# A change to a kernel

A Trainium2 kernel in raw Bass. Each change is traced through the code before it is run; then its result is given, and at the end why.

## The inputs

From the reference program:

~~~python
D_MODEL = 2048
BATCH = 1
SEQ = 256
DEPTH = 2
MIX_WIDTH = D_MODEL
EPS = 1e-6
LRU_WIDTH = MIX_WIDTH // 2
LRU_BLOCKS = 8
LRU_BLOCK_W = LRU_WIDTH // LRU_BLOCKS
CONV_W = 4
LRU_C = 8.0
MLSTM_WIDTH = MIX_WIDTH // 2
MLSTM_HEADS = 4
MLSTM_DV = MLSTM_WIDTH // MLSTM_HEADS
MLSTM_DK = MLSTM_DV // 2
MLSTM_QK = MLSTM_HEADS * MLSTM_DK
MLSTM_CHUNK = 128
AB_IN = 2 * LRU_WIDTH + 2 * MLSTM_QK + 2 * MLSTM_WIDTH + 2 * MLSTM_HEADS
SB_HEADS = 16
SB_HEAD_DIM = MIX_WIDTH // SB_HEADS
SB_BLOCK = 128
FFN_HIDDEN = ((8 * D_MODEL // 3 + 255) // 256) * 256
kernel_name = "hybrid_rglru_mlstm_stickbreaking_adaln"
_drawn_inputs = setup_inputs
def setup_inputs(seed: int = 0) -> dict:
    key = jax.random.key(seed)
    ks = jax.random.split(key, 24)
    f32 = jnp.float32
    ne, no = (DEPTH + 1) // 2, DEPTH // 2
    def nrm(k, shape, scale):
        return jax.random.normal(k, shape, f32) * scale
    u = jax.random.uniform(ks[13], (ne, LRU_WIDTH), f32, 0.9, 0.999)
    mlstm_gate_b = jnp.stack([nrm(ks[14], (ne, MLSTM_HEADS), 0.1),
                              jax.random.uniform(ks[15], (ne, MLSTM_HEADS), f32, 3.0, 6.0)], axis=1)
    return {
        "x": nrm(ks[0], (BATCH, SEQ, D_MODEL), 1.0),
        "c": nrm(ks[1], (BATCH, D_MODEL), 1.0),
        "ada_w": nrm(ks[2], (DEPTH, 2, D_MODEL, 3 * D_MODEL), 0.5 * D_MODEL ** -0.5),
        "ada_b": nrm(ks[3], (DEPTH, 2, 3 * D_MODEL), 0.02),
        "norm_g": 1.0 + nrm(ks[4], (DEPTH, 2, D_MODEL), 0.02),
        "final_g": 1.0 + nrm(ks[5], (D_MODEL,), 0.02),
        "ffn_w1": nrm(ks[6], (DEPTH, D_MODEL, FFN_HIDDEN), D_MODEL ** -0.5),
        "ffn_w3": nrm(ks[7], (DEPTH, D_MODEL, FFN_HIDDEN), D_MODEL ** -0.5),
        "ffn_w2": nrm(ks[8], (DEPTH, FFN_HIDDEN, D_MODEL), FFN_HIDDEN ** -0.5),
        "ab_w_in": nrm(ks[9], (ne, D_MODEL, AB_IN), D_MODEL ** -0.5),
        "ab_w_out": nrm(ks[10], (ne, MIX_WIDTH, D_MODEL), MIX_WIDTH ** -0.5),
        "lru_conv_w": nrm(ks[11], (ne, CONV_W, LRU_WIDTH), CONV_W ** -0.5),
        "lru_conv_b": nrm(ks[12], (ne, LRU_WIDTH), 0.02),
        "lru_gate_w": nrm(ks[16], (ne, 2, LRU_BLOCKS, LRU_BLOCK_W, LRU_BLOCK_W), LRU_BLOCK_W ** -0.5),
        "lru_gate_b": nrm(ks[17], (ne, 2, LRU_WIDTH), 0.02),
        "lru_lambda": jnp.log(u) - jnp.log1p(-u),
        "mlstm_gate_b": mlstm_gate_b,
        "mlstm_norm_g": 1.0 + nrm(ks[18], (ne, MLSTM_WIDTH), 0.02),
        "sb_w_qkv": nrm(ks[19], (no, D_MODEL, 3 * SB_HEADS * SB_HEAD_DIM), D_MODEL ** -0.5),
        "sb_w_out": nrm(ks[20], (no, SB_HEADS * SB_HEAD_DIM, D_MODEL), (SB_HEADS * SB_HEAD_DIM) ** -0.5),
    }
def setup_inputs(seed=0):
    import zlib
    import numpy as np
    out = dict(_drawn_inputs(seed))
    spreads = {}
    factors = {'norm_g': 4.498,
     'final_g': 7.544,
     'lru_conv_b': 8.0,
     'lru_gate_b': 8.0,
     'mlstm_norm_g': 27.36}
    for name, (base, spread) in spreads.items():
        noise = np.random.default_rng([zlib.crc32(name.encode()), seed]).standard_normal(out[name].shape)
        drawn = base * np.exp(spread * noise) if base else spread * noise
        out[name] = __import__('jax').numpy.asarray(drawn.astype(out[name].dtype))
    for name, factor in factors.items():
        out[name] = (out[name] * factor).astype(out[name].dtype)
    return out
~~~

## The kernel

This version passes the check below. Parts that the changes do not touch are left out, as marked.

~~~python
from contextlib import ExitStack
import concourse.bass as bass
from concourse import mybir
ALU = mybir.AluOpType
ACT = mybir.ActivationFunctionType
AX = mybir.AxisListType
F32 = mybir.dt.float32
F32R = mybir.dt.float32r
P = 128
T = 256
D = 2048
KT = D // P
FFN = 5632
FT = FFN // P
# ... lines 15 to 18 left out
DH = 128
LT = 8
LRU_C = 8.0
GROUPS = [16, 16, 12]
CH = 4
HALF = D // 2
HK = KT // 2
NEVER = -1e30
STRIPS, STRIP = 4, 32
# ... lines 28 to 33 stand in the diff
OUT0 = IN0 + 6
FFN0 = OUT0 + DOWN
IN1 = FFN0 + FFN_BODIES
OUT1 = IN1 + 12
FFN1 = OUT1 + DOWN
BODIES = FFN1 + FFN_BODIES
LAST_UPDATE = [None, OUT0, FFN0 + FFN_BODIES - DOWN, OUT1, BODIES - DOWN]
# ... lines 41 to 45 left out
UPDATES = {"out0": 0, "down0": KT, "out1": KT * 4, "down1": KT * 5}
STORED = {"q": (0, 0, 0, 8, float(DH) ** -0.5), "k": (4, 0, 4, 8, 1.0)}
FULL = ("o", "x_branch", "y_branch")
FULL_UNITS = (2, 2, 2, 2, 2, 3, 1, 2, 1, 2, 2, 2, 1, 1, 1, 1, 1, 2, 2, 2, 2, 2, 2, 2)
# ... lines 50 to 67 left out
FULL_LOADS = 9
def run_stream(eng, body, between):
    def bodies(first, count, kind, pair=0, units=0, q=0, i0=0):
# ... lines 71 to 99 stand in the diff
    between("prologue", None)
    for j in range(6):
        body(IN0 + j, FULL[j // 2], 0, j % 2, 0, 0)
    body(OUT0, "out0", 0, 0, 37, 2, True)
    body(OUT0 + 1, "out0", 0, 1, 38, 2)
    body(OUT0 + 2, "out0", 0, 2, 39, 2)
    body(OUT0 + 3, "out0", 0, 3, 40, 0, last=True)
# ... lines 107 to 109 left out
    body(IN1, "q", 0, 0, 72, 2, True)
# ... lines 111 to 131 left out
def full_units(slot):
    first = EARLY + sum(FULL_UNITS[:slot])
    return range(first, first + FULL_UNITS[slot])
def splits_ahead(n, s, kind, units, raw_start):
    if kind in FULL:
# ... lines 137 to 139 left out
    return units >= 0 or s < 2
def split_next(n, s, raw_start_next):
    if raw_start_next and s >= 2:
        return n + 1, s, True
    return (*split_lead(n, s), False)
def second_width(kind, s, i):
# ... lines 146 to 151 stand in the diff
    return fresh and kind in NORM_OF
def raw_start_next(units, last):
    return last and units >= 0
def bass_trunk(nc, xT, c_row, wts, ada, ada_b, norm_g, wgate, conv, lru_w, lru_b, lam, gate_b, mnorm_g, rows, out):
    with ExitStack() as ctx:
        def sb(name, shape, dt=F32):
            return ctx.enter_context(nc.sbuf_tensor(name, shape, dt))
        def sem(name):
            return ctx.enter_context(nc.semaphore(name))
        ps = ctx.enter_context(nc.psum_tensor("ps", [P, 8, 512], F32))
# ... lines 162 to 164 left out
        hn = sb("hn", [P, KT, 2, T], F32R)
        with nc.sbuf_tensor("mid_space", [P, KT, 2, T], F32) as mid_space:
            pass
        mid = sb("mid", [P, KT, 2, T], F32R)
# ... lines 169 to 177 left out
        work = sb("work", [P, 34, T])
# ... lines 179 to 210 left out
        names = """c_loaded c_spread norm_consts_loaded small_loaded lru_w_loaded stored
            extra_loaded x_squared squares_added start_scaled start_ready start_done qk_summed v_summed v_stored
            high_ready low_ready halves_multiplied chunks_evicted half_added half_stored
# ... lines 214 to 220 stand in the diff
            decay_rows rows_written rows_spread rstd_written gate_cols gate_cols_read m_scores_raw m_weights m_masked m_scored m_products m_floor_ready m_den_abs m_normed
            m_squared m_square_summed m_meansq m_roots m_rstd_rows m_rstd_spread m_gated m_out m_high
            conv_tap conv_ready lru_gates_ready lru_tanh lru_decay lru_a_ready lru_in_gated lru_root_in
# ... lines 224 to 226 left out
        S = {n: sem(n) for n in names}
        x_loaded = [sem(f"x_loaded{q}") for q in range(4)]
        O, X, Y = (work[:, i:i + 8, :] for i in (8, 16, 24))
# ... lines 230 to 235 stand in the diff
        m_weight = flat(work[:, 24:27, :])[:, 0:T + P]
        m_score = flat(work[:, 24:27, :])[:, T + P:2 * (T + P)]
        m_floor = work[:, 27, :]
# ... lines 239 to 243 left out
        s_vtok = flat(work[:, 12:16, :]).rearrange("p (j n) -> p j n", j=2)
        def s_soft(w):
            return flat(work[:, 16 + 3 * w:19 + 3 * w, :]).rearrange("p (h n) -> p h n", h=2)
# ... lines 247 to 253 left out
        head_rstd = flat(mid_space[:, HM:HM + 2, :, :].rearrange("p a b t -> p (a b) t")).rearrange("p (h t) -> p h t", h=HM)
# ... lines 255 to 260 left out
        tokens = flat(work[:, 12:29, :])[:, 0:KT * (T + 1)].rearrange("p (k t) -> p k t", t=T + 1)
        raw_col = lamt[:, 0, 0:2]
        rstd_kept = work[:, 33, :]
        gained = work[:, 12:28, :]
# ... lines 265 to 270 stand in the diff
            return shut_r[:, :].rearrange("p (a t) -> p a t", a=1).to_broadcast([P, 2, P])
        wg = work[:, 30, 0:8 * KT].rearrange("p (k g) -> p k g", g=8)
        extra = flat(work[:, 16:24, :])
        start_squares = work[:, 0:KT, :]
        rstd_full = work[:, 31, :]
        def mod_vec(i, m=slice(0, KT)):
# ... lines 277 to 301 left out
        def _(sp):
# ... lines 303 to 313 left out
            def full_body(n):
                for s in range(CH):
                    sp.wait_ge(S["halves_multiplied"], n * 8 + 2 * s + 2 + CREDIT)
                    sp.dma_start(raw[:, s, :], wts[n * CH + s + CH + KT, :, :]).then_inc(weight_loaded[s], 16)
                    for u in full_units(n * CH + s):
                        ahead = u + FULL_RING
                        if ahead < EARLY + FULL_RINGED + 2:
# ... lines 321 to 327 stand in the diff
                    if units >= 0:
                        held = place_of(s, starts_raw(kind, fresh))
                        if starts_raw(kind, fresh) and held < 2:
                            sp.wait_ge(S["halves_multiplied"], n * 8 + 2 * held + 2 + CREDIT)
                        else:
                            sp.wait_ge(S["low_ready"], n * 8 + 2 * held + 2)
                        chunk = place_of(s, raw_start_next(units, last)) + CH + KT
                        sp.dma_start(raw[:, s, :], wts[bass.ds(n * CH + chunk, 1), :, :].rearrange("a p n -> p (a n)"))\
                          .then_inc(weight_loaded[s], 16)
                    for u in units_at(s, units):
                        sp.wait_ge(S["unit_done"], pair * 2 + u + 1)
                        sp.dma_start(adaw[:, u % 2, :], ada[bass.ds(pair * 2 + u, 1), :, :].rearrange("a p n -> p (a n)"))\
                          .then_inc(ada_loaded[u % 2], 16)
# ... lines 341 to 370 left out
        def _(pool):
# ... lines 372 to 386 left out
            def squares(norm):
                done = 31 * (norm - 1)
                pool.wait_ge(S["variance_ready"], norm)
                pool.wait_ge(S["chunks_evicted"], LAST_UPDATE[norm] * CH + 1 + CREDIT)
                pool.memset(squares_sum, 0.0).then_inc(S["square_step"], 1)
                def squared(m):
                    xm = x[:, bass.ds(m, 1), :].rearrange("p a t -> p (a t)")
                    pool.wait_ge(S["chunks_evicted"], m + LAST_UPDATE[norm] * CH + 1 + CREDIT)
                    pool.wait_ge(S["square_step"], m * 2 + done + 1)
                    pool.tensor_tensor(square, xm, xm, ALU.mult).then_inc(S["square_step"], 1)
# ... lines 397 to 426 left out
        def _(act):
            def split(n, s, skips, h, width=HALF):
# ... lines 429 to 433 left out
                else:
                    act.wait_ge(S["halves_multiplied"], n * 8 + 2 * s + h + 1 - 4 * skips)
                act.activation(whigh[:, (2 * s + h) % 4, 0:width], raw[:, place, h * HALF:h * HALF + width], ACT.Copy)\
                   .then_inc(S["high_ready"], 5 if skips and s == 2 and h == 0 else 1)
            def gained_tile(m):
                act.wait_ge(S["chunks_evicted"], LAST_UPDATE[4] * CH + m + 1 + CREDIT)
                act.activation(gained[:, m, :], x[:, m, :], ACT.Copy, scale=gains[:, 4, m:m + 1]).then_inc(S["gained_ready"], 1)
            def tokens_tile(norm, m):
                if m >= 12:
                    act.wait_ge(S["chunks_evicted"], LAST_UPDATE[norm] * CH + m + 1 + CREDIT)
                act.activation(tokens[:, m, 0:T], x[:, m, :], ACT.Copy, scale=slope[:, m:m + 1]).then_inc(S["tokens_ready"], 1)
            def full_body(n, kind, i):
                for s in range(CH):
# ... lines 447 to 453 left out
                    act.wait_ge(S["halves_multiplied"], n * 8 + 2 * s + 2 + CREDIT)
                    if kind == "o":
                        act.activation(O[:, m, :], chunk, ACT.Tanh, scale=0.5).then_inc(S["chunks_evicted"], 1)
                    elif kind == "x_branch":
                        act.activation(X[:, m, :], chunk, ACT.Copy)
                        act.activation(XC[:, m, :], chunk, ACT.Identity, scale=convw[:, m, 3:4], bias=convw[:, m, 4:5])\
                           .then_inc(S["chunks_evicted"], 1)
                    else:
# ... lines 462 to 468 stand in the diff
                    if last and s == CH - 1:
# ... lines 470 to 477 stand in the diff
                            act.wait_ge(S["slope_ready"], norm + KT)
                            act.wait_ge(S["chunks_evicted"], LAST_UPDATE[norm] * CH + 12 + CREDIT)
                            act.activation(tokens[:, :, T], mod_vec(3 * norm), ACT.Copy).then_inc(S["tokens_ready"], 1)
                        for m in TOKEN_TILES[s][0]:
                            tokens_tile(norm, m)
                    if kind in STORED and not (starts_raw(kind, fresh) and s < 2):
                        first, tiles, number, numbers, factor = STORED[kind]
                        act.wait_ge(S["halves_multiplied"], n * 8 + 2 * s + 2 + CREDIT)
                        dst = work_tile(i * tiles + (first + s))
                        act.activation(dst, ps[:, bank(kind, s), T:2 * T], ACT.Copy, scale=factor)\
                           .then_inc(S["half_stored"], 1)
                    if kind[:2] == "up" and s % 2:
                        act.wait_ge(S["chunks_evicted"], n * CH + s + CREDIT)
                        if starts_raw(kind, fresh) and s == 1:
                            act.activation(work[:, 2, :], work[:, 0, :], ACT.Silu, bias=raw_col[:, 0:1]).then_inc(S["silu_ready"], 1)
                        else:
                            act.activation(work[:, 2 + s // 2, :], work[:, s // 2, :], ACT.Silu).then_inc(S["silu_ready"], 1)
                    if ahead:
                        split(*chunk, 1, second_width(kind, s, i))
                    if raw_start_next(units, last):
                        for m in TOKEN_TILES[s][1]:
                            tokens_tile(norm, m)
                    if kind == "down1short" and last:
                        for part in TOKEN_TILES[s]:
                            for m in part:
                                gained_tile(m)
                    for stage in inner.get(s, ()):
                        between(*stage)
            def norm(i):
                act.wait_ge(S["chunks_evicted"], LAST_UPDATE[i] * CH + KT + CREDIT)
                act.activation(last_square, x[:, KT - 1, :], ACT.Square).then_inc(S["last_squared"], 1)
                act.wait_ge(S["variance_ready"], i + 1)
                act.activation(rstd[:, :], ps[:, 7, 0:2], ACT.Sqrt, scale=1.0 / D, bias=epsb[:, 0:1]).then_inc(S["std_ready"], 1)
# ... lines 511 to 518 left out
            def between(name, c):
                if name == "start":
                    act.sem_inc(S["high_ready"], OUT0 * 8)
                elif name == "norm":
                    norm(c)
                elif name == "prologue":
# ... lines 525 to 528 left out
                    for b in range(4):
                        act.wait_ge(S["c_spread"], b + 1)
                        act.activation(cact[:, b * 512:b * 512 + 512], ps[:, b, :], ACT.Silu).then_inc(S["c_ready"], 1)
                    act.wait_ge(S["consts_ready"], 4)
                    act.activation(warm[:, :], epsb[:, :], ACT.Sqrt)
                    act.activation(tri_r[:, :], tri[:, :], ACT.Copy).then_inc(S["masks_ready"], 1)
                    act.activation(minus_r[:, :], minus[:, :], ACT.Copy).then_inc(S["masks_ready"], 1)
                    act.activation(ident_r[:, :], ident[:, :], ACT.Copy).then_inc(S["masks_ready"], 1)
                    act.activation(shut_r[:, :], shut[:, :], ACT.Copy).then_inc(S["masks_ready"], 1)
                    act.wait_ge(S["variance_ready"], 1)
                    act.activation(rstd_full, ps[:, 7, 0:T], ACT.Sqrt, scale=1.0 / D, bias=epsb[:, 0:1]).then_inc(S["std_ready"], 1)
# ... lines 540 to 546 left out
                    for b in range(4):
                        act.wait_ge(S["qk_summed"], b + 1)
                        act.activation(flat(work[:, 2 * b:2 * b + 2, :]), ps[:, b, :], ACT.Copy).then_inc(S["chunks_evicted"], 1)
                elif name == "gate_sums":
                    act.wait_ge(S["gates_summed"], 1)
                    act.wait_ge(S["strips_clear"], 1)
                    for j in range(STRIPS):
                        rows_j = slice(j * STRIP, j * STRIP + 2 * HM)
                        act.activation(gate_sum[rows_j, :], ps[rows_j, 4, 0:T], ACT.Copy).then_inc(S["gate_halves"], 1)
                elif name == "gate_rows":
                    act.dma_start(flat(GW), lru_w).then_inc(S["lru_w_loaded"], 16)
# ... lines 558 to 626 left out
                elif name == "lru_out":
                    act.wait_ge(S["lru_out"], c + 1)
                    act.activation(mid[:, 8 + c, 0, :], Y[:, c, :], ACT.Copy).then_inc(S["lru_high"], 1)
# ... lines 630 to 639 left out
                elif name == "soft_parts":
                    for w in range(2):
                        act.wait_ge(S["s_masked"], (c * 2 + w) * 4 + 4)
                        act.activation(s_parts(w)[0], s_soft(w), ACT.Copy).then_inc(S["s_soft_high"], 1)
# ... lines 644 to 647 left out
                elif name in ("values", "last_values"):
                    for w in range(2):
                        act.wait_ge(S["s_out"], c * 2 + w + 1)
                        act.activation(mid[:, bass.ds(c * 4 + 2 * w, 2), 0, :],
                                       ps[:, 4 + 2 * w, :].rearrange("p (h t) -> p h t", h=2), ACT.Copy).then_inc(S["s_high"], 1)
            run_stream(act, body, between)
        @block.vector
        def _(dve):
# ... lines 656 to 660 left out
            def split(n, s, skips, h, width=HALF):
                dve.wait_ge(S["high_ready"], n * 8 + 2 * s + h + 1)
                half = (2 * s + h) % 4
# ... lines 664 to 666 left out
            def add_unit(place, u, first):
                if u == 0 and first is not None:
                    dve.wait_ge(S["mod_added"], first)
                dve.tensor_tensor_reduce(out=place, in0=place, in1=cact[:, :], scale=1.0, scalar=0.0, op0=ALU.mult,
                                         op1=ALU.add, accum_out=dots[:, u:u + 1]).then_inc(S["unit_done"], 1)
            def add_to_mod(first, units):
                dve.wait_ge(S["unit_done"], first + units + 2)
                columns = mod[:, bass.ds(first, units)]
                dve.tensor_tensor(columns, columns, dots[:, 0:units], ALU.add).then_inc(S["mod_added"], units)
            def units_of(pair, units, s):
                for u in units_at(s, units):
                    dve.wait_ge(ada_loaded[u % 2], (pair + (u // 2 + ADA_LOADS)) * 16 + 16)
                    add_unit(adaw[:, u % 2, :], u, pair * 2)
            def halves_sum(s):
                return ps[:, s, :].rearrange("p (h t) -> p t h", h=2)
            def sum_halves(dst, s):
                dve.tensor_reduce(dst, halves_sum(s), AX.X, ALU.add).then_inc(S["chunks_evicted"], 1)
            def update_x(n, s, kind, q, i):
                norm = {"out0": 0, "down0": 1, "out1": 2, "down1": 3}[kind]
                count = q * KT + i * CH + UPDATES[kind] + s
# ... lines 687 to 691 left out
                dve.scalar_tensor_tensor(tmp, ps[:, s, 0:T], gate, xm, ALU.mult, ALU.add).then_inc(S["half_added"], 1)
                dve.wait_ge(S["half_added"], count + 1)
                dve.scalar_tensor_tensor(xm, ps[:, s, T:2 * T], gate, tmp, ALU.mult, ALU.add).then_inc(S["chunks_evicted"], 1)
            def full_body(n, kind):
                first = full_units(n * CH)[0]
# ... lines 697 to 707 left out
                        between(*stage)
                    for u in full_units(slot)[1:]:
                        unit(u)
# ... lines 711 to 717 stand in the diff
                    if raw_start_next(units, last) and s == 0:
                        slopes(NORM_BEHIND[kind])
# ... lines 720 to 729 stand in the diff
                            rescaled(NORM_OF[kind], dst, s)
                            dve.wait_ge(S["raw_scaled"], 2 * (NORM_OF[kind] - 1) + s + 1)
                            dve.tensor_scalar(dst, dst, raw_col[:, s:s + 1], factor, ALU.add, ALU.mult).then_inc(S["chunks_evicted"], 1)
                        else:
                            dve.wait_ge(S["half_stored"], i * numbers + (number + s + 1) - 2)
                            dve.scalar_tensor_tensor(dst, ps[:, bank(kind, s), 0:T], factor, dst, ALU.mult, ALU.add)\
                               .then_inc(S["chunks_evicted"], 1)
                    elif kind == "vs":
                        if s < 2:
                            dve.wait_ge(S["chunks_evicted"], n * CH + s + CREDIT)
                            dve.sem_inc(S["chunks_evicted"], 1)
                        elif s == 3:
                            for j in range(2):
                                dve.tensor_copy(s_vtok[:, j, :], ps[:, 2 + j, :]).then_inc(S["chunks_evicted"], 1)
                    elif kind[:2] == "up":
                        j = s // 2
                        if s % 2 == 0:
                            if raw_start and s == 0:
                                rescaled(NORM_OF[kind], work[:, 0, :], 0)
                                dve.wait_ge(S["raw_scaled"], 2 * (NORM_OF[kind] - 1) + 1)
                                dve.sem_inc(S["chunks_evicted"], 1)
                            else:
                                sum_halves(work[:, j, :], s)
                        else:
                            layer = int(kind[2])
                            tile = i * 2 + j
                            count = q * GROUPS[0] + i * 2 + (layer * FT + j)
                            if raw_start and s == 1:
                                rescaled(NORM_OF[kind], work[:, 4, :], 1)
                                dve.wait_ge(S["raw_scaled"], 2 * (NORM_OF[kind] - 1) + 2)
                                dve.sem_inc(S["chunks_evicted"], 1)
                                dve.wait_ge(S["silu_ready"], count + 1)
                                dve.scalar_tensor_tensor(work[:, 6, :], work[:, 4, :], raw_col[:, 1:2], work[:, 2, :], ALU.add, ALU.mult)\
                                   .then_inc(S["hidden_product"], 1)
                            else:
                                sum_halves(work[:, 4 + j, :], s)
                                dve.wait_ge(S["silu_ready"], count + 1)
                                dve.wait_ge(S["chunks_evicted"], n * CH + s + 1 + CREDIT)
                                dve.tensor_tensor(work[:, 6 + j, :], work[:, 2 + j, :], work[:, 4 + j, :], ALU.mult)\
                                   .then_inc(S["hidden_product"], 1)
                            dve.wait_ge(S["hidden_product"], count + 1)
                            high = mid[:, bass.ds(tile, 1), 0, :].rearrange("p a t -> p (a t)")
                            low = mid[:, bass.ds(tile, 1), 1, :].rearrange("p a t -> p (a t)")
                            dve.tensor_copy(high, work[:, 6 + j, :]).then_inc(S["hidden_high"], 1)
                            dve.wait_ge(S["hidden_high"], count + 1)
                            dve.tensor_tensor(low, work[:, 6 + j, :], high.bitcast(F32), ALU.subtract).then_inc(S["hidden_ready"], 1)
                    else:
                        update_x(n, s, kind.replace("short", ""), q, i)
                    if ahead:
# ... lines 779 to 785 stand in the diff
                    add_to_mod(pair * 2, units)
            def mixer_inputs():
                dve.wait_ge(S["small_loaded"], 16 * 6)
                dve.scalar_tensor_tensor(lamt[:, 0, :], lamb[:, :], -1.0, lamb[:, :], ALU.mult, ALU.max).then_inc(S["lam_abs"], 1)
                dve.tensor_scalar(lrub[:, :, :], lrub[:, :, :], 0.5, None, ALU.mult)
                dve.tensor_scalar(mng[:, :], mng[:, :], 0.5, None, ALU.mult)
            def mixer_constants():
# ... lines 793 to 805 left out
                dve.tensor_scalar(lruc[:, 1, :], t, -LRU_C / 2, None, ALU.mult).then_inc(S["lam_ready"], 1)
# ... lines 807 to 814 left out
            def rescaled(i, dst, s):
                dve.tensor_copy(raw_col[:, s:s + 1], ps[:, s, T:T + 1]).then_inc(S["raw_columns"], 1)
                dve.tensor_tensor(dst, ps[:, s, 0:T], rstd_kept, ALU.mult).then_inc(S["raw_scaled"], 1)
# ... lines 818 to 824 left out
            def low(i, k):
                dve.wait_ge(S["hn_high_ready"], KT * (i - 1) + k + 1)
                dve.scalar_tensor_tensor(hn[:, k, 1, :], normed(k // 4)[:, k % 4, :], mod_vec(3 * i)[:, k:k + 1],
                                         hn[:, k, 0, :].bitcast(F32), ALU.add, ALU.subtract).then_inc(S["hn_ready"], 1)
            def norm(i):
# ... lines 830 to 834 left out
                if i == 4:
                    for first, tiles in OUT_PARTS:
                        part = slice(first, first + tiles)
                        dve.wait_ge(S["gained_ready"], first + tiles)
# ... lines 839 to 850 left out
            def between(name, c):
                if name == "start":
                    dve.sem_inc(S["unit_done"], 2)
                    dve.sem_inc(S["low_ready"], OUT0 * 8)
                    dve.sem_inc(S["s_low"], 2)
# ... lines 856 to 957 left out
                elif name == "conv":
                    n = c
                    dve.wait_ge(S["chunks_evicted"], (IN0 + 2) * CH + n + 1 + CREDIT)
# ... lines 961 to 966 left out
                elif name == "lru":
                    pair = (2 * c, 2 * c + 1)
# ... lines 969 to 975 left out
                elif name == "lru_end":
                    pair = (2 * c, 2 * c + 1)
# ... lines 978 to 986 left out
                elif name == "lru_out":
                    dve.wait_ge(S["chunks_evicted"], (IN0 + 4) * CH + c + 1 + CREDIT)
                    dve.wait_ge(S["lru_state"], c + 1)
                    dve.tensor_tensor(Y[:, c, :], Y[:, c, :], XC[:, c, :], ALU.mult).then_inc(S["lru_out"], 1)
# ... lines 991 to 999 left out
                elif name == "soft_parts":
                    for w in range(2):
                        high, low = s_parts(w)
                        dve.wait_ge(S["s_soft_high"], c * 2 + w + 1)
                        dve.tensor_tensor(low, s_soft(w), high.bitcast(F32), ALU.subtract).then_inc(S["s_soft_low"], 1)
                elif name in ("values", "last_values"):
                    for w in range(2):
                        dve.wait_ge(S["s_high"], c * 2 + w + 1)
                        m = mid[:, bass.ds(c * 4 + 2 * w, 2), :, :]
                        dve.tensor_tensor(m[:, :, 1, :], ps[:, 4 + 2 * w, :].rearrange("p (h t) -> p h t", h=2),
                                          m[:, :, 0, :].bitcast(F32), ALU.subtract).then_inc(S["s_low"], 1)
            run_stream(dve, body, between)
        @block.tensor
        def _(pe):
            def fresh_half(n, kind):
                src = mid if kind[:3] == "out" else hn
                pe.wait_ge(S["chunks_evicted"], n * CH + 2)
                pe.wait_ge(S["low_ready"], n * 8 + 3)
                for kk in range(KT):
                    if kk == HK:
                        pe.wait_ge(S["low_ready"], n * 8 + 4)
                    if kind == "out0":
                        if kk == 0:
                            pe.wait_ge(S["lru_in"], LT)
                        pe.wait_ge(S["mixer_low"], kk // 4 + 1 if kk < 8 else kk - 8 + 3)
                    elif kind == "out1":
# ... lines 1026 to 1029 left out
                        pe.wait_ge(S["s_low"], kk // 2 + 1 + 2)
                    w = slice(kk % HK * P, kk % HK * P + P)
                    for s in range(2):
                        half = 2 * s + kk // HK
# ... lines 1034 to 1037 left out
                        if kk % HK == HK - 1 and (s == 0 or kk == KT - 1):
                            ins.then_inc(S["halves_multiplied"], s + 1)
            def raw_pair(n, kind):
                norm = NORM_OF[kind]
                for s in range(2):
                    pe.wait_ge(S["chunks_evicted"], n * CH + s + 1)
                    place = place_of(s, True)
                    pe.wait_ge(weight_loaded[place], weight_count(n, place))
                    for k in range(KT):
                        pe.wait_ge(S["tokens_ready"], (KT + 1) * (norm - 1) + k + 2)
                        ins = pe.matmul(ps[:, s, 0:T + 1], raw[:, place, k * P:k * P + P], tokens[:, k, :], start=k == 0, stop=k == KT - 1,
                                        skip_group_check=True)
                        if s == 0 and k == VARIANCE_AT:
                            variance(norm)
# ... lines 1052 to 1073 stand in the diff
                for s in range(CH):
                    pe.wait_ge(S["chunks_evicted"], n * CH + s + 1)
                    pe.wait_ge(weight_loaded[s], weight_count(n, s))
                    for k in range(KT):
                        ins = pe.matmul(ps[:, s, 0:T], raw[:, s, k * P:k * P + P], hn_full[:, k, :], start=k == 0, stop=k == KT - 1)
                    ins.then_inc(S["halves_multiplied"], 2)
                    for stage in FULL_PE.get(n * CH + s, ()):
                        between(*stage)
            def start_tile(k):
# ... lines 1083 to 1090 left out
                for b in range(4):
                    col = D // 2 + b % 2 * 512
                    ins = pe.matmul(ps[:, 4 + b, :], hn_full[:, k, b // 2 * P:b // 2 * P + P], place[:, col:col + 512],
                                    start=k == 0, stop=k == KT - 1)
                    if k == KT - 1:
# ... lines 1096 to 1104 stand in the diff
                    raw_pair(n, kind)
                elif fresh:
                    fresh_half(n, kind)
# ... lines 1108 to 1114 stand in the diff
                        awaits_tokens = starts_raw(kind, fresh) and s == 2
                        for k in range(min(HK, kts - h * HK)):
                            kk = h * HK + k
                            if awaits_tokens:
                                pe.wait_ge(S["hn_ready"], KT * (NORM_OF[kind] - 1) + kk + 1)
                            if kind[:4] == "down":
                                if kk >= kts - 4 or kk % 4 == 0:
                                    first = q * GROUPS[0] + int(kind[4]) * FT
                                    pe.wait_ge(S["hidden_ready"], first + (kk + 1 if kk >= kts - 4 else kk + 4))
                            w = slice(k * P, k * P + P)
                            if k % 2:
                                pe.matmul(ps[:, bank(kind, s), T:2 * T], wlow[:, half, w], src[:, kk, 0, :], start=False, stop=False,
                                          skip_group_check=True)
                            ins = pe.matmul(ps[:, bank(kind, s), :], whigh[:, half, w], src[:, kk, :, :], start=kk == 0, stop=kk == kts - 1,
                                            skip_group_check=True)
                            if k % 2 == 0:
# ... lines 1131 to 1136 stand in the diff
                for _ in range(times):
                    pe.matmul(ps[:, 6, 0:P], ones[:, :], ones[:, :], start=True, stop=True)
            def column_sums(squares, first, final):
                for j in range(2):
                    ins = pe.matmul(ps[:, 7, j:j + 1], squares[:, j * P:j * P + P], ones[:, 0:1], start=first and j == 0,
# ... lines 1142 to 1158 left out
            def between(name, c):
                if name == "start":
                    pe.sem_inc(S["halves_multiplied"], CREDIT)
# ... lines 1162 to 1197 left out
                elif name == "head":
# ... lines 1199 to 1201 left out
                    if c == 0:
# ... lines 1203 to 1207 left out
                        pe.wait_ge(S["chunks_evicted"], CREDIT)
# ... lines 1209 to 1246 left out
                elif name == "scores":
                    pe.wait_ge(S["chunks_evicted"], (c * 3 + (IN1 + 2)) * CH + CREDIT)
# ... lines 1249 to 1268 left out
                elif name == "values":
                    pe.wait_ge(S["chunks_evicted"], (c * 3 + (IN1 + 3)) * CH + CREDIT)
# ... lines 1271 to 1281 left out
def kernel(x, c, ada_w, ada_b, norm_g, final_g, ffn_w1, ffn_w3, ffn_w2, ab_w_in, ab_w_out, lru_conv_w, lru_conv_b,
           lru_gate_w, lru_gate_b, lru_lambda, mlstm_gate_b, mlstm_norm_g, sb_w_qkv, sb_w_out):
    import numpy as np
    import concourse.bacc as bacc
    from concourse.bass_utils import run_bass_kernel_spmd as run
    def chunks(w):
        k, n = w.shape
        return w.reshape(k // P, P, n // P, P).transpose(2, 1, 0, 3).reshape(n // P, P, k)
    x, ada_w, w_in = np.asarray(x), np.asarray(ada_w), np.asarray(ab_w_in)[0]
    w1, w3, w2 = (np.asarray(w) for w in (ffn_w1, ffn_w3, ffn_w2))
    wts = np.zeros((KT + BODIES * CH, P, D), w_in.dtype)
    at = [0]
# ... lines 1294 to 1309 stand in the diff
    w_out = np.asarray(ab_w_out)[0]
    put(chunks(np.concatenate([w_out[1024:], w_out[:1024]])))
    put_ffn(0)
    qkv = np.asarray(sb_w_qkv)[0]
    for g in range(4):
        for j, layout in enumerate((chunks, chunks, token_chunks)):
            put(layout(qkv[:, j * D + g * 512:j * D + g * 512 + 512]))
    put(chunks(np.asarray(sb_w_out)[0]))
    put_ffn(1)
    def cols(a, lead):
# ... lines 1320 to 1346 left out
~~~

## The check

Each version is built for the chip and then run in the instruction-level simulator with its race detector on. The run must end, and the outputs must be finite and agree with the reference within bounds. A version can fail by a data race, a semaphore race, a deadlock, NaN or inf, wrong values, a read of memory that it has not written, or a refusal by the build. The simulator fills memory that was never written with NaN and refuses most reads of bytes that still belong to an earlier tile.

## Change 1, to the kernel above

~~~diff
--- before.py
+++ after.py
@@ -28,6 +28,9 @@
 CREDIT = 4
 EARLY = 2 * KT
 UP = [2 * n // CH for n in GROUPS]
+PLAIN = [2, 0, 0]
+PAIRS = [(u - p) // 2 for u, p in zip(UP, PLAIN)]
+QUAD = 4
 DOWN = KT // CH
 FFN_BODIES = sum(UP) + DOWN * len(GROUPS)
 IN0 = 0
@@ -71,29 +74,39 @@
         with eng.Fori(0, count) as i:
             body(i + first, kind, q, i + i0, i * (units // 2) + pair, units)
     def ffn(first, layer):
-        up, down = f"up{layer}", f"down{layer}"
+        up, down, gates, values = f"up{layer}", f"down{layer}", f"gates{layer}", f"values{layer}"
+        def ups(q, b, pair, units):
+            body(b, up, q, 0, pair, units, True)
+            body(b + 1, up, q, 1, pair + 1, units)
+        def pairs(q, b, pair, units):
+            body(b, gates, q, 0, pair, units)
+            body(b + 1, values, q, 0, pair + 1, units)
+            with eng.Fori(1, PAIRS[q]) as i:
+                body(b + 2 * i, gates, q, i, i * 2 + pair, units, turn=True)
+                body(b + 2 * i + 1, values, q, i, i * 2 + (pair + 1), units)
         def group(q, pair, units):
             b = q * (UP[0] + DOWN) + first
-            peel = 0 if q else 1
-            if peel:
-                body(b, up, q, 0, pair, units, True)
-            with eng.Fori(peel, UP[0]) as i:
-                body(b + i, up, q, i, i + pair, units)
+            if q == 0:
+                ups(q, b, pair, units)
+            pairs(q, b + PLAIN[q], pair + PLAIN[q], units)
             units = 0 if layer else units
-            with eng.Fori(0, DOWN) as i:
-                body(b + UP[0] + i, down, q, i, i + (pair + UP[0]), units)
+            body(b + UP[q], down, q, 0, pair + UP[q], units, turn=True)
+            with eng.Fori(1, DOWN) as i:
+                body(b + UP[q] + i, down, q, i, i + (pair + UP[q]), units)
         b = first + 2 * (UP[0] + DOWN)
         if layer:
             group(0, 88, 2)
             group(1, 0, 0)
-            bodies(b, UP[2], up, q=2)
-            bodies(b + UP[2], DOWN - 1, down + "short", q=2)
+            pairs(2, b, 0, 0)
+            body(b + UP[2], down + "short", 2, 0, 0, 0, turn=True)
+            bodies(b + UP[2] + 1, DOWN - 2, down + "short", q=2, i0=1)
             body(b + UP[2] + DOWN - 1, down + "short", 2, DOWN - 1, 0, -1, last=True)
         else:
             for q in range(2):
                 group(q, q * (UP[0] + DOWN) + 40, 2)
-            bodies(b, UP[2], up, 64, 2, q=2)
-            bodies(b + UP[2], 2, down + "short", 70, 2, q=2)
+            pairs(2, b, 64, 2)
+            body(b + UP[2], down + "short", 2, 0, 70, 2, turn=True)
+            body(b + UP[2] + 1, down + "short", 2, 1, 71, 2)
             body(b + UP[2] + 2, down + "short", 2, 2, 0, 0)
             body(b + UP[2] + 3, down + "short", 2, 3, 0, 0, last=True)
     between("start", None)
@@ -146,6 +159,12 @@
     if "short" in kind and (s < 2 or not isinstance(i, int) or i < DOWN - 1):
         return (GROUPS[2] - HK) * P
     return HALF
+def is_pair(kind):
+    return kind[:5] == "gates" or kind[:6] == "values"
+def quad(kind, q, i):
+    return i * QUAD + 2 * PLAIN[q], i * QUAD + (2 * PLAIN[q] + q * GROUPS[0] + int(kind.replace("short", "")[-1]) * FT)
+def turned_quad(kind, q, i):
+    return quad(kind, q, PAIRS[q] - 1 if kind[:4] == "down" else i - 1)
 def place_of(s, raw_start):
     return (s + 2) % CH if raw_start else s
 def starts_raw(kind, fresh):
@@ -214,7 +233,7 @@
             unit_done mod_added c_ready consts_ready pick_ready
             square_step last_squared squares_total variance_ready std_ready rstd_ready rstd_spread slope_ready scaled_ready
             hn_high_ready hn_ready final_ready
-            silu_ready hidden_product hidden_high hidden_ready
+            silu_ready hidden_product hidden_turned hidden_high hidden_ready
             lam_abs lam_exp lam_ready
             tokens_ready gained_ready rstd_stored raw_columns raw_scaled
             masks_ready strips_clear strip_pick_ready gates_summed gate_halves gate_rows forget_abs forget_exp forget_log
@@ -230,6 +249,8 @@
         GW, XC = lru_space[:, 0:8, :], lru_space[:, 8:16, :]
         def flat(ap):
             return ap.rearrange("p a t -> p (a t)")
+        silu_gates = flat(work[:, 0:4, :]).rearrange("p (j n) -> p j n", j=2)
+        hidden_tokens = flat(work[:, 4:8, :]).rearrange("p (j n) -> p j n", j=2)
         def work_tile(i):
             return flat(work[:, bass.ds(i, 1), :])
         vtok = [flat(work[:, 16 + 4 * j:20 + 4 * j, :]) for j in range(2)]
@@ -265,6 +286,8 @@
         def normed(j):
             return work[:, 8:12, :] if j % 2 == 0 else work[:, 29:33, :]
         ident_f = ident_r[:, :].bitcast(F32)
+        def turned_tiles(b):
+            return ps[:, 4 + b, :].rearrange("p (f t) -> p f t", f=2)
         def masked_blocks(b):
             return ps[:, b, :].rearrange("p (a t) -> p a t", a=2)[:, :, 0:P]
         def mask():
@@ -321,7 +344,7 @@
                             load_unit(ahead)
                         elif u >= EARLY + FULL_RINGED and u + 2 < EARLY + sum(FULL_UNITS):
                             load_unit(u + 2)
-            def body(n, kind, q, i, pair, units, fresh=False, inner={}, last=False):
+            def body(n, kind, q, i, pair, units, fresh=False, inner={}, last=False, turn=False):
                 if kind in FULL:
                     return full_body(n)
                 for s in range(CH):
@@ -462,7 +485,7 @@
                         act.activation(Y[:, m, :], chunk, ACT.Gelu_apprx_tanh).then_inc(S["chunks_evicted"], 1)
                     for stage in FULL_ACT.get(slot, ()):
                         between(*stage)
-            def body(n, kind, q, i, pair, units, fresh=False, inner={}, last=False):
+            def body(n, kind, q, i, pair, units, fresh=False, inner={}, last=False, turn=False):
                 if kind in FULL:
                     return full_body(n, kind, i)
                 for s in range(CH):
@@ -470,8 +493,21 @@
                         act.activation(warm[:, :], epsb[:, :], ACT.Sqrt)
                     ahead = splits_ahead(n, s, kind, units, starts_raw(kind, fresh))
                     chunk = split_next(n, s, raw_start_next(units, last))
+                    if turn and s == 0:
+                        tile, count = turned_quad(kind, q, i)
+                        for b in range(2):
+                            act.wait_ge(S["hidden_turned"], count + (2 * b + 2 - QUAD * (1 + int(kind.replace("short", "")[-1]))))
+                            act.activation(mid[:, bass.ds(tile + 2 * b, 2), 0, :], turned_tiles(b), ACT.Copy).then_inc(S["hidden_high"], 2)
                     if ahead:
                         split(*chunk, 0)
+                    if kind[:5] == "gates" and s == 3:
+                        tile, count = quad(kind, q, i)
+                        act.wait_ge(S["halves_multiplied"], n * 8 + 8 + CREDIT)
+                        act.wait_ge(S["hidden_product"], count)
+                        for j in range(2):
+                            act.activation(silu_gates[:, j, :], ps[:, j, :], ACT.Silu).then_inc(S["silu_ready"], 2)
+                        act.wait_ge(S["silu_ready"], count + QUAD)
+                        act.sem_inc(S["chunks_evicted"], CH)
                     if raw_start_next(units, last):
                         norm = NORM_BEHIND[kind]
                         if s == 0:
@@ -711,7 +747,7 @@
                 add_to_mod(first, full_units(slot)[-1] + 1 - first)
                 if n == IN0 + 5:
                     between(*FULL_DVE[24][0])
-            def body(n, kind, q, i, pair, units, fresh=False, inner={}, last=False):
+            def body(n, kind, q, i, pair, units, fresh=False, inner={}, last=False, turn=False):
                 if kind in FULL:
                     return full_body(n, kind)
                 for s in range(CH):
@@ -720,10 +756,31 @@
                     raw_start = starts_raw(kind, fresh)
                     ahead = splits_ahead(n, s, kind, units, raw_start)
                     chunk = split_next(n, s, raw_start_next(units, last))
+                    if kind[:6] == "values":
+                        units_of(pair, units, s)
+                    if turn and s == 0:
+                        tile, count = turned_quad(kind, q, i)
+                        for b in range(2):
+                            dve.wait_ge(S["hidden_high"], count + 2 * b + 2)
+                            m = mid[:, bass.ds(tile + 2 * b, 2), :, :]
+                            dve.tensor_tensor(m[:, :, 1, :], turned_tiles(b), m[:, :, 0, :].bitcast(F32), ALU.subtract)\
+                               .then_inc(S["hidden_ready"], 2)
                     if ahead:
                         split(*chunk, 0)
-                    dve.wait_ge(S["halves_multiplied"], n * 8 + 2 * s + 2 + CREDIT)
-                    if kind in STORED:
+                    if not is_pair(kind):
+                        dve.wait_ge(S["halves_multiplied"], n * 8 + 2 * s + 2 + CREDIT)
+                    if kind[:6] == "values" and s == 3:
+                        tile, count = quad(kind, q, i)
+                        dve.wait_ge(S["halves_multiplied"], n * 8 + 8 + CREDIT)
+                        dve.wait_ge(S["silu_ready"], count + QUAD)
+                        for j in range(2):
+                            dve.tensor_tensor(hidden_tokens[:, j, :], silu_gates[:, j, :], ps[:, 2 + j, :], ALU.mult)\
+                               .then_inc(S["hidden_product"], 2)
+                        dve.wait_ge(S["hidden_product"], count + QUAD)
+                        dve.sem_inc(S["chunks_evicted"], CH)
+                    elif is_pair(kind):
+                        pass
+                    elif kind in STORED:
                         first, tiles, number, numbers, factor = STORED[kind]
                         dst = work_tile(i * tiles + (first + s))
                         if raw_start and s < 2:
@@ -779,7 +836,8 @@
                         split(*chunk, 1, second_width(kind, s, i))
                     for stage in inner.get(s, ()) if s == 3 else ():
                         between(*stage)
-                    units_of(pair, units, s)
+                    if kind[:6] != "values":
+                        units_of(pair, units, s)
                     for stage in inner.get(s, ()) if s < 3 else ():
                         between(*stage)
                 if units > 0:
@@ -1052,22 +1110,36 @@
                         elif s == 0 and k == SPREAD_AT:
                             spread(norm)
                     ins.then_inc(S["halves_multiplied"], 2)
-            def tokens_body(n, kind, inner):
+            def turn_quad(kind, q, i):
+                tile, count = turned_quad(kind, q, i)
+                pe.wait_ge(S["hidden_product"], count + QUAD)
+                pe.wait_ge(S["hidden_ready"], count)
+                for f in range(QUAD):
+                    for j in range(2):
+                        ins = pe.transpose(turned_tiles(f // 2)[:, f % 2, j * P:j * P + P], hidden_tokens[:, j, f * P:f * P + P], ident_f)
+                    if f % 2:
+                        ins.then_inc(S["hidden_turned"], 2)
+            def tokens_body(n, kind, q, i, turn, inner):
+                first_bank = 0 if kind[:5] == "gates" else 2
                 for s in range(CH):
                     for h in range(2):
                         pe.wait_ge(S["low_ready"], n * 8 + 2 * s + h + 1)
                         half = (2 * s + h) % 4
+                        if s == 0 and h == 0 and is_pair(kind):
+                            pe.wait_ge(S["chunks_evicted"], n * CH + (2 if kind[:5] == "gates" and not turn else 0))
                         for j in range(2):
                             tok = slice(j * P, j * P + P)
-                            if s == 0 and h == 0:
+                            if s == 0 and h == 0 and kind == "vs":
                                 pe.wait_ge(S["chunks_evicted"], n * CH + 1 + j)
                             for k in range(2):
                                 kk = 4 * s + 2 * h + k
                                 w = slice(k * 512, k * 512 + 512)
                                 for first, a, b in ((kk == 0, 0, whigh), (False, 0, wlow), (False, 1, whigh)):
-                                    ins = pe.matmul(ps[:, 2 + j, :], hn[:, kk, a, tok], b[:, half, w], start=first,
+                                    ins = pe.matmul(ps[:, first_bank + j, :], hn[:, kk, a, tok], b[:, half, w], start=first,
                                                     stop=kk == KT - 1 and a == 1, skip_group_check=True)
                         ins.then_inc(S["halves_multiplied"], 1)
+                        if turn and s == 0 and h == 0:
+                            turn_quad(kind, q, i)
                     for stage in inner.get(s, ()):
                         between(*stage)
             def full_body(n):
@@ -1096,9 +1168,9 @@
                         ins.then_inc(S["v_summed"], 1)
                 if k < KT - 1:
                     ins.then_inc(S["start_done"], 1)
-            def body(n, kind, q, i, pair, units, fresh=False, inner={}, last=False):
-                if kind == "vs":
-                    return tokens_body(n, kind, inner)
+            def body(n, kind, q, i, pair, units, fresh=False, inner={}, last=False, turn=False):
+                if kind == "vs" or is_pair(kind):
+                    return tokens_body(n, kind, q, i, turn, inner)
                 if kind in FULL:
                     return full_body(n)
                 if starts_raw(kind, fresh):
@@ -1108,7 +1180,10 @@
                 src = mid if kind[:3] in ("out", "dow") else hn
                 kts = GROUPS[2] if "short" in kind else KT
                 for s in range(2 if fresh else 0, CH):
-                    pe.wait_ge(S["chunks_evicted"], n * CH + (min(s + 3, CH) if kind == "k" else s + 1))
+                    if turn:
+                        pe.wait_ge(S["chunks_evicted"], n * CH + (CH if s >= 2 else 0))
+                    else:
+                        pe.wait_ge(S["chunks_evicted"], n * CH + (min(s + 3, CH) if kind == "k" else s + 1))
                     for h in range(2):
                         pe.wait_ge(S["low_ready"], n * 8 + 2 * s + h + 1)
                         half = (2 * s + h) % 4
@@ -1131,6 +1206,8 @@
                                 pe.matmul(ps[:, bank(kind, s), T:2 * T], wlow[:, half, w], src[:, kk, 0, :], start=False, stop=False,
                                           skip_group_check=True)
                         ins.then_inc(S["halves_multiplied"], 1)
+                        if turn and s == 0 and h == 0:
+                            turn_quad(kind, q, i)
                     for stage in inner.get(s, ()):
                         between(*stage)
             def keep_busy(times):
@@ -1294,16 +1371,21 @@
     def put(c):
         wts[at[0]:at[0] + c.shape[0], :, :c.shape[2]] = c
         at[0] += c.shape[0]
+    def token_chunks(w):
+        k, n = w.shape
+        return w.reshape(k // 512, 4, P, n // 512, 512).transpose(3, 0, 2, 1, 4).reshape(n * k // (P * D), P, D)
     def put_ffn(layer):
         first = 0
         for n in GROUPS:
             cols = slice(first * P, (first + n) * P)
-            put(np.stack([chunks(w1[layer][:, cols]), chunks(w3[layer][:, cols])], axis=1).reshape(2 * n, P, D))
+            plain = 4 if first == 0 else 0
+            lead = slice(first * P, (first + plain) * P)
+            put(np.stack([chunks(w1[layer][:, lead]), chunks(w3[layer][:, lead])], axis=1).reshape(2 * plain, P, D))
+            for m in range(first + plain, first + n, 4):
+                for w in (w1, w3):
+                    put(token_chunks(w[layer][:, m * P:m * P + 512]))
             put(chunks(w2[layer][cols]))
             first += n
-    def token_chunks(w):
-        k, n = w.shape
-        return w.reshape(k // 512, 4, P, n // 512, 512).transpose(3, 0, 2, 1, 4).reshape(n * k // (P * D), P, D)
     put(w_in[:, 2048:4096].reshape(KT, P, D))
     put(chunks(w_in[:, 4096:5120]))
     put(chunks(w_in[:, :2048]))
~~~

### Trace

1. Hunks in order.
- Constants: UP = [8, 8, 6], PLAIN = [2, 0, 0], PAIRS = [3, 4, 3], QUAD = 4.
- `run_stream`: up bodies after the first two become gates/values pairs, and the first down body of each group is peeled with `turn=True`.
- Helpers `is_pair`, `quad`, `turned_quad`.
- New semaphore `hidden_turned`.
- Views `silu_gates` (work 0-3), `hidden_tokens` (work 4-7), `turned_tiles` (banks 4, 5).
- SP: signature only.
- Activation: copies turned tiles to `mid` high, writes silu from banks 0, 1, adds CH to `chunks_evicted`.
- Vector: low parts, products, its own CH increment, and `units_of` moved earlier for values.
- PE: `turn_quad`, `tokens_body` on banks 0/1 or 2/3, and a new `chunks_evicted` wait in turned downs.
- Host: weight order.

2. Host layout. `token_chunks` on a [2048, 512] slice reshapes to (4,4,128,1,512), transposes to (1,4,128,4,512) and ends as (4,128,2048). Chunk s then holds K tiles 4s..4s+3, 512 columns each. PE uses `kk = 4 * s + 2 * h + k` with `slice(k * 512, ...)` inside half h, which agrees. Group 0 puts 8 plain chunks (2 bodies), then 3 × 8 chunks, for 32 in all; 8 bodies × 4 = 32. Group 2 has 3 × 8 = 24 = 6 × 4. Offsets match `b + UP[q]`.

3. Do pair numbers and unit counts shift? Layer 0 group 0: ups 40, 41; gates 42, 44, 46; values 43, 45, 47; downs 48..51. The short group runs 64..69, then 70, 71. Every body that loads units keeps its old number. `bodies(..., DOWN - 2, ..., i0=1)` gives i = 1, 2 and the last body is 3, so the order holds.

4. Quad counters. Two plain ups raise `hidden_product`, `silu_ready`, `hidden_high` and `hidden_ready` to 4. The first pair has tile 4, count 4, and each of the four is raised by 4 (two increments of 2). Group 0's last pair has i = 2: tile 12, count 12, ending at 16. Group 1 starts at 16 and ends at 32; group 2 ends at 44. `turned_quad` for downs gives tile 12, 12 and 8. `hidden_turned` skips the 4 plain tiles per layer: layer 0 first waits 4 + 2 - 4 = 2; layer 1 waits 48 + 2 - 8 = 42, when 40 have come earlier. All agree.

5. `chunks_evicted` for gates at n. After body m all evictions total 4m + 8. A first gates body waits 4n + 2, meaning banks 0, 1 of body n-1 were evicted. A turned one waits 4n, meaning gates n-2 was evicted. Values at n waits 4n, so everything through n-2 is out, including the earlier values or up body that used banks 2, 3. A turned down waits 4n for s < 2 (gates n-2) and 4n + 4 for s ≥ 2 (values n-1). Banks are safe by these counts, given update_x's printed `ps[:, s, ...]`.

6. Can Activation's `sem_inc` overtake Vector's, so that one total is met by the wrong party? Vector adds CH in values n-1 at s = 3 before `split(*chunk, 1, ...)`, which makes low_ready of chunk (n, 1). Activation's increment in gates n follows `wait_ge(halves_multiplied, n * 8 + 8 + CREDIT)`, and PE cannot finish those halves without that low_ready. Conversely, Vector's increment in values n+1 needs PE halves whose high_ready comes from Activation's `split(*chunk, 1, ...)` in gates n at s = 3, after its own `sem_inc`. Both directions are ordered.

7. Silu buffer reuse. Activation writes work 0-3 after `wait_ge(S["hidden_product"], count)`, so all earlier products have read them. After the plain ups, work 0-1 were read by Activation itself and work 2-3 by products counted in 4. The `silu_ready` waits cover Vector's read. Every byte of the 4 × 256 view is written by the two 512-wide activations.

8. `hidden_tokens` reuse. PE transposes read it after `hidden_product` count + 4. Vector's next overwrite in values waits for that body's eight halves, issued after the transposes. The Trainium skill's TensorE page says matmuls start and complete in program order, and a transpose is a matmul in transpose mode, so this closes. In downs, update_x at s = 0 waits halves 2, after the transposes between h = 0 and h = 1.

9. Banks 4 and 5. PE waits `hidden_ready >= count`, so Vector's last read of the previous turn is done, and Activation's read preceded it through `hidden_high`. Within one turn, f = 1 finishes bank 4 and increments by 2; Activation reads bank 4 while PE fills bank 5. Vector reads bank 4 after `hidden_high` count + 2, when Activation is on bank 5. The Trainium skill's PSUM page makes any two engines in one bank × quadrant a collision; these waits separate them. Earlier users of bank 4, such as `gate_sums` in layer 0 and `values` in layer 1, precede that layer's FFN.

10. Does the turn deadlock? PE at n finishes s = 0 h = 0 from low_ready made at body n-1, s = 2, then waits for products of values n-1. Vector makes those after PE's halves of n-1, which need nothing from n. Activation waits for `hidden_turned` at the start of n, with splits for (n, 0) and (n, 1) already done. Vector waits for `hidden_high` before split (n, 2), which PE reaches later. No cycle. The moved `units_of` awaits Vector's own earlier `mod_added` and loads that SP issues on `unit_done`, behind its `low_ready` waits; SP's order is unchanged.

11. Down reads of the turned quad. For kts = 16, h = 0 reads tiles 0..7, waiting at most first + 8. The turn then writes 12..15; h = 1 waits first + 12, then kk + 1. For kts = 12 the turn writes 8..11 and h = 1 begins at 8. No tile is read early. Overwriting `mid` in the next group follows `hidden_turned`, hence PE's earlier downs.

12. Operands. The product takes one SBUF and one PSUM input, the low part likewise. Transposes are 128 × 128 fp32 with `ident_f`, placing features on partitions and tokens in columns, as `src[:, kk]` needs. Shared counters that change writer: `hidden_high` goes from Vector to Activation, ordered through hidden_product and the transposes. The definitions of `bank`, `tmp` and `units_at` are left out, and so is the question whether Pool walks the stream; no printed line opposes the new use.

13. Weighing: no step ends in a fault. The riskiest access is the shared `chunks_evicted` increments from two engines, closed by the splits placed after each `sem_inc`. The forecast is a pass, with the left-out lines as the remaining doubt.

Verdict before the run: it passes the check (chance of passing: 80 in 100).

### Result

The version passed the check.

## Why change 1 passed

A near version deadlocked:

~~~text
DeadlockException: Deadlock detected!
simulate(): machine quiescent with 30 timeline(s) still parked — deadlock:
  core 0 I-11197: parked on SemWait { wait: SyncWait { sync_type: semaphore, id: 126, ant_name: Some("low_ready"), wait_mode: sem_ge_reg, wait_value: None, wait_reg: Some("PE_tmp_11194") }, receive_overhead_ns: 29 }
  core 0 I-18132: parked on SemWait { wait: SyncWait { sync_type: semaphore, id: 126, ant_name: Some("low_ready"), wait_mode: sem_ge_reg, wait_value: None, wait_reg: Some("SP_tmp_421") }, receive_overhead_ns: 0 }
[cut]
~~~

From that version to this one:

~~~diff
--- before.py
+++ after.py
@@ -497,5 +497,5 @@
                         tile, count = turned_quad(kind, q, i)
                         for b in range(2):
-                            act.wait_ge(S["hidden_turned"], count + 2 * b + 2)
+                            act.wait_ge(S["hidden_turned"], count + (2 * b + 2 - QUAD * (1 + int(kind.replace("short", "")[-1]))))
                             act.activation(mid[:, bass.ds(tile + 2 * b, 2), 0, :], turned_tiles(b), ACT.Copy).then_inc(S["hidden_high"], 2)
                     if ahead:
~~~

The easiest place to break was the offset in Activation's wait on `hidden_turned`. The `count` from `quad` numbers every hidden tile, but `turn_quad` raises `hidden_turned` only for turned tiles, and the first two up bodies of each layer make 4 plain tiles.

The first turned gates body has tile 4 and count 4. PE raises `hidden_turned` to 2, then 4. This version waits for 4 + 2 - 4 = 2, then 4. The near version waited for 6 at b = 0, and no further turn could come. In layer 1 the first count is 48, with 40 turned tiles before it; `QUAD * (1 + int(...))` subtracts 8 and gives 42 and 44.

In the near version Activation stops before `split(*chunk, 0)`, and Vector stops on `hidden_high` for 6, which stands at 4. No later low halves are made. The message shows PE and SP parked on `low_ready`. Likely these are that body's chunk 2: PE wants n * 8 + 5 and SP n * 8 + 6, on the reading that the left-out `split_lead` runs two chunks ahead. Activation's own park is not among the printed lines. The only differing line is that wait. The rule comes from the code: a wait must count what its own increments count.

The trace in hindsight. The forecast was right. Step 4 decided it: it separated the tiles counted by `hidden_product` from those counted by `hidden_turned` and recomputed both layers, a first wait of 2, and 42 after 40. That is the spot where the near version stopped, although step 13 named `chunks_evicted` as the riskiest access.

Steps 6 and 10 rest on the left-out `split_lead` for which chunk is split when; step 12 leaves `bank`, `tmp` and `units_at` open. The pass settles these for the simulated run only; behaviour on the chip is not run.

To carry over. When a change adds a semaphore that only some tiles raise but computes its wait from a count of all tiles, subtract the tiles that bypass it and check the first wait in each layer against the increments that exist by then.
